# A change to a kernel

A Trainium2 kernel in raw Bass. Each change is traced through the code before it is run; then its result is given, and at the end why.

## The inputs

From the reference program:

~~~python
D_MODEL = 1024
BATCH = 1
SEQ = 256
DEPTH = 2
CHUNK = 64
N_MIXERS = 3
ROPE_THETA = 500000.0
EPS = 1e-6
NEG = -1e30
SWA_HEADS = 16
SWA_KV_HEADS = 2
SWA_HEAD_DIM = 64
SWA_WINDOW = 128
SWA_WINDOW_CHUNKS = SWA_WINDOW // CHUNK
SWA_ROT_DIM = SWA_HEAD_DIM // 4
SWA_QKV_DIM = (SWA_HEADS + 2 * SWA_KV_HEADS) * SWA_HEAD_DIM
SSM_D_INNER = 2 * D_MODEL
SSM_HEAD_DIM = 64
SSM_HEADS = SSM_D_INNER // SSM_HEAD_DIM
SSM_GROUPS = 8
SSM_STATE = 128
SSM_CONV = 4
SSM_BLOCK = CHUNK
SSM_CONV_DIM = SSM_D_INNER + 2 * SSM_GROUPS * SSM_STATE
SSM_IN_DIM = SSM_D_INNER + SSM_CONV_DIM + SSM_HEADS
MLA_HEADS = 16
MLA_Q_RANK = 768
MLA_KV_RANK = 256
MLA_NOPE_DIM = 64
MLA_ROPE_DIM = 32
MLA_V_DIM = 64
MLA_Q_BLOCK = 128
MLA_DOWN_DIM = MLA_Q_RANK + MLA_KV_RANK + MLA_ROPE_DIM
D_FF = 3584
N_EXPERTS = 8
TOP_K = 2
kernel_name = 'hybrid_swa_ssd_mla_moe_trunk'
~~~

The reference program's inputs, by name, type and shape:

~~~text
x: float32 [1, 256, 1024]
positions: int32 [1, 256]
ln_mix: float32 [2, 1024]
ln_ffn: float32 [2, 1024]
ln_final: float32 [1024]
swa_w_qkv: float32 [1, 1024, 1280]
swa_b_qkv: float32 [1, 1280]
swa_sinks: float32 [1, 16]
swa_w_o: float32 [1, 1024, 1024]
ssm_w_in: float32 [1, 1024, 6176]
ssm_conv_w: float32 [1, 4, 4096]
ssm_conv_b: float32 [1, 4096]
ssm_dt_bias: float32 [1, 32]
ssm_a_log: float32 [1, 32]
ssm_d: float32 [1, 32]
ssm_norm: float32 [1, 2048]
ssm_w_out: float32 [1, 2048, 1024]
mla_w_down: float32 [0, 1024, 1056]
mla_q_norm: float32 [0, 768]
mla_kv_norm: float32 [0, 256]
mla_w_uq: float32 [0, 768, 1536]
mla_w_ukv: float32 [0, 256, 2048]
mla_w_o: float32 [0, 1024, 1024]
ffn_w_gu: float32 [1, 1024, 7168]
ffn_w_down: float32 [1, 3584, 1024]
moe_w_router: float32 [1, 1024, 8]
moe_w_gu: float32 [1, 8, 1024, 7168]
moe_w_down: float32 [1, 8, 3584, 1024]
~~~

## The kernel

This version passes the check below. Parts that the changes do not touch are left out, as marked.

~~~python
import math
from contextlib import ExitStack
import numpy as np
import concourse.bass as bass
from concourse import mybir
ALU = mybir.AluOpType
ACT = mybir.ActivationFunctionType
F32 = mybir.dt.float32
F32R = mybir.dt.float32r
I32 = mybir.dt.int32
BF16 = mybir.dt.bfloat16
AXX = mybir.AxisListType.X
AXXY = mybir.AxisListType.XY
P = 128
T = 256
TT = T // P
# ... lines 17 to 20 left out
HEADS, KV, HD = 16, 2, 64
# ... lines 22 to 30 left out
DI = 2 * D
KI = DI // P
G, REP, N = 8, 4, 128
SH = G * REP
CONV = 4
# ... lines 36 to 44 left out
ROUNDS = -(-T // SMALL)
# ... lines 46 to 64 left out
def expert_ring():
    places, at, size = [], FIRST_LAP[0] * FF, len(FIRST_LAP) * FF
    for i in range(ROUND_CHUNKS):
        if i < len(FIRST_LAP):
            places.append(FIRST_LAP[i] * FF)
            continue
# ... lines 71 to 77 left out
def build(nc, x, positions, ln_mix, ln_ffn, ln_final, swa_w_qkv, swa_b_qkv, swa_sinks, swa_w_o,
# ... lines 79 to 86 left out
    with ctx:
# ... lines 88 to 109 left out
        for c in range(KI // 2):
# ... lines 111 to 114 left out
        GR0, SO0, MOE0 = Z0 + 8, Z0 + 8 + 2 * G, Z0 + 8 + 2 * G + KI // 2
# ... lines 116 to 138 left out
        cwT = masks[:, 3].rearrange("p (j c) -> p j c", j=CONV)
# ... lines 140 to 142 left out
        vT = sb("vT", [P, P])
# ... lines 144 to 181 left out
        hT_hi, hT_lo, hT, ring, w_hi = phase(
            HT_AT, hT_hi=((KD, T), F32R), hT_lo=((KD, T), F32R), hT=((KD, T), F32), ring=((RING, SLOT), F32),
            w_hi=((SPLIT, SLOT), F32R))
        _, _, decay_mov, decay_stat, after, ident_r, w_lo = phase(
            HT_AT, under_hT_hi=((KD, T), F32), under_hT_lo=((KD, T), F32), decay_mov=((TT, REP, P), F32R),
            decay_stat=((2, 3, P), F32R), after=((P,), F32R), ident_r=((P,), F32R), w_lo=((RING, SLOT), F32R))
        qkv, kd, qT, kT, vmid, prob, pT, oT_hi, bias_q1, mask_pair = phase(
            qkv=((TT, QKV), F32), kd=((TT, KV, 2, HD), F32), qT=((PAIRS, T), F32), kT=((KV, T), F32),
            vmid=((KV * HD,), F32), prob=((TT, HEADS, P), F32), pT=((HEADS, P), F32),
            oT_hi=((PAIRS, T), F32R), bias_q1=((512,), F32), mask_pair=((2 * CH,), BF16))
        oT_lo, = phase(oT_lo=((PAIRS, T), F32R))
# ... lines 193 to 201 left out
        f_hT_hi, f_hT_lo = phase(f_hT_hi=((KF, T), F32R), f_hT_lo=((KF, T), F32R))
        f_sg, f_hh = xs[:, 0].rearrange("p (t n) -> p t n", t=TT), xs[:, 1].rearrange("p (t n) -> p t n", t=TT)
        z, = phase(z=((G, TT, 256), F32))
        U, = phase(28160, U=((4, T + 3), F32))
        acc, Xdt, arg, yg_T, sq_acc, XC_last = phase(
            32768, acc=((4, T), F32), Xdt=((TT, REP * 64), F32), arg=((3, REP, P), F32), yg_T=((2, T), F32),
            sq_acc=((2, T), F32), XC_last=((4, T), F32))
        XC = [xs[:, 0].rearrange("p (a b) -> p a b", b=T), xs[:, 1].rearrange("p (a b) -> p a b", b=T), XC_last]
        dtw, = phase(58368, dtw=((KD, SH), F32))
        yT_hi, yT_lo = phase(yT_hi=((KI, T), F32R), yT_lo=((KI, T), F32R))
        skip = rt[:, 10]
        dt_parts = acc[:, 0]
# ... lines 214 to 216 left out
        raw_hT, = phase(raw_hT=((KD, T), F32))
        ffn_gain, logits_T, cmp8, sel_first = phase(
            3 * 4 * sum(w for _, w in SETS), ffn_gain=((D,), F32), logits_T=((T,), F32), cmp8=((2, TT, E * E), F32),
# ... lines 220 to 222 left out
        of_head, of_group, fold = part_masks[:, 8:8 + REP], part_masks[:, 16:16 + G], part_masks[:, 32:32 + SH]
        bank = [ctx.enter_context(nc.psum_tensor(f"bank{i}", [P, 512], F32)) for i in range(8)]
# ... lines 225 to 236 left out
        def quad_of(q):
            return slice(q * QUAD, (q + 1) * QUAD)
# ... lines 239 to 248 left out
        def down_at(b, q):
            if b == 0:
                return quad_of(q // 2), slice(q % 2 * 512, (q % 2 + 1) * 512)
            return quad_of(2), slice(q * 256, (q + 1) * 256)
# ... lines 253 to 262 left out
        def tiles_of(s):
            return slice(SETS[s][0] // P, SETS[s][0] // P + BLOCKS * SETS[s][1] // P)
# ... lines 265 to 285 left out
        c_sums, c_sumsT, c_parts, c_stat, c_abx, c_exp0 = map(
            sem, ("c_sums", "c_sumsT", "c_parts", "c_stat", "c_abx", "c_exp0"))
        c_proj, c_u, c_pad, c_conv, c_xc, c_xT, c_cb, c_abc, c_xd, c_exp, c_m, c_y, c_yadd = map(
            sem, ("c_proj", "c_u", "c_pad", "c_conv", "c_xc", "c_xT", "c_cb", "c_abc", "c_xd",
                  "c_exp", "c_m", "c_y", "c_yadd"))
        c_gated, c_sq, c_norm, c_var, c_sqrt, c_yTsb = map(
            sem, ("c_gated", "c_sq", "c_norm", "c_var", "c_sqrt", "c_yTsb"))
# ... lines 293 to 304 left out
        hT_his, hT_los, o_los, f_This, c_yThi = map(sem, ("hT_his", "hT_los", "o_los", "f_This", "c_yThi"))
        block = ctx.enter_context(nc.Block())
        @block.sync
        def _(sp):
            sp.dma_start(gains0[0:16, :], ln_mix.rearrange("l (k p) -> (l k) p", p=P)).then_inc(gains0_loaded, 16)
            for n in range(SO0):
                if n == 2:
                    for t in range(TT):
                        sp.dma_start(pos_i[:, t:t + 1], positions[0, t * P:(t + 1) * P].unsqueeze(1)
# ... lines 314 to 317 left out
            def expert_load(e, i):
# ... lines 319 to 321 left out
                else:
                    rows = slice(DOWN_ROWS * P * (c - GU_CHUNKS), DOWN_ROWS * P * (c - GU_CHUNKS + 1))
# ... lines 324 to 332 left out
            with sp.Fori(0, rounds) as it:
# ... lines 334 to 339 left out
                sp.wait_ge(c_abx, G)
# ... lines 341 to 346 left out
                sp.wait_ge(c_y, G)
                sp.wait_ge(c_yThi, KI)
                sp.wait_ge(c_yTsb, KI)
# ... lines 350 to 366 left out
        def _(pool_e):
# ... lines 368 to 398 left out
            for p, rank in enumerate(RANK_AT):
# ... lines 400 to 407 left out
            for g in range(G):
                pool_e.wait_ge(c_yTsb, 2 * g + 2)
                pool_e.tensor_tensor(yg_T, yg_T, yg_T, ALU.mult)
                pool_e.drain()
                pool_e.tensor_tensor(sq_acc, sq_acc, yg_T, ALU.add).then_inc(c_sq, 1)
                pool_e.drain()
        @block.scalar
        def _(act):
            for t, loaded in enumerate((x0_loaded, x1_loaded)):
# ... lines 417 to 432 left out
            def ahead(n):
                while split[0] <= min(n, MOE0 - 1):
                    m = split[0]
                    act.wait_ge(slot_loaded[m % RING], loads_until(m))
                    if m >= SPLIT:
                        act.wait_ge(chunk_used, m - SPLIT + 1)
                    if SO0 <= m + RING - SPLIT < MOE0:
                        dense_load(act, m + RING - SPLIT)
                    w = sum(p[3] * p[1] for p in stream[m])
                    act.activation(w_hi[:, m % SPLIT, 0:w], ring[:, m % RING, 0:w], ACT.Copy).then_inc(hi_ready, 1)
                    split[0] += 1
# ... lines 444 to 448 left out
            def norm_hi(q, pieces=range(4)):
                for i in pieces:
                    act.wait_ge(hT_done, 4 * q + i + 1)
                    part = (slice(None), slice((i % 2) * 4, (i % 2) * 4 + 4), slice((i // 2) * P, (i // 2 + 1) * P))
                    act.activation(hT_hi[part], hT[part], ACT.Copy).then_inc(hT_his, 1)
# ... lines 454 to 471 left out
            act.activation(root_table[:, 7:8], ident[:, 7:8], ACT.Exp)
            ahead(6)
            def heads_T(part):
                if part == 0:
                    act.wait_ge(qkT_mm, 1)
                    act.activation(kT.rearrange("p a (t n) -> p t a n", t=TT),
                                   bank[0][:].rearrange("p (t a n) -> p t a n", t=TT, a=KV), ACT.Copy).then_inc(qkT_sb, 1)
                for t in range(TT):
                    act.wait_ge(qkT_mm, 2 + 2 * part + t)
                    act.activation(qT[:, 4 * part:4 * part + 4, t * P:(t + 1) * P],
                                   bank[6 + t][:].rearrange("p (a b) -> p a b", b=P), ACT.Copy).then_inc(qkT_sb, 1)
            def exponentials(part, t):
                act.wait_ge(sm_sub, 2 * part + t + 1)
                act.activation(of_part(t, 2, part), of_part(t, 2, part), ACT.Exp)
                for p in range(2):
                    for i in range(4):
                        s = p * PAIRS + 4 * part + i
                        ins = act.activation(prob[:, t, s], bank[S_BANKS[part, t][p]][:, i * P:(i + 1) * P], ACT.Exp,
                                             scale=HD ** -0.5, bias=sm[:, t, 1, s:s + 1],
                                             accum_out=sm[:, t, 3, s:s + 1])
                ins.then_inc(sm_exp, 1)
            def weights_T(part, t):
                if part == 1:
                    act.wait_ge(o_mm, t + 1)
                for p in range(2):
                    act.wait_ge(pT_mm, 4 * part + 2 * t + p + 1)
                    s = p * PAIRS + 4 * t
                    act.activation(pT[:, s:s + 4, :], bank[S_BANKS[part, t][p]][:].rearrange("p (a b) -> p a b", b=P),
                                   ACT.Copy).then_inc(pT_sb, 1)
            def heads_out(part, t):
                act.wait_ge(o_mm, 2 * part + t + 1)
                act.activation(oT_hi[:, 4 * part:4 * part + 4, t * P:(t + 1) * P],
                               bank[O_BANK[part, t]][:].rearrange("p (a b) -> p a b", b=P), ACT.Copy).then_inc(o_sb, 1)
# ... lines 505 to 533 left out
            for j in range(NJ + 1):
                for b in range(TT):
                    if j < NJ:
# ... lines 537 to 540 left out
                        act.activation(f_sg[:, b], bank[b][:], ACT.Silu, scale=inv_of(1)[:, b:b + 1]).then_inc(f_silu, 1)
                    else:
                        ahead(FDN0 + 1)
                if j >= 1:
                    for b in range(TT):
                        act.wait_ge(f_T, 2 * (j - 1) + b + 1)
                        act.activation(f_hT_hi[:, 4 * (j - 1):4 * j, b * P:(b + 1) * P],
                                       bank[4 + b][:].rearrange("p (a b) -> p a b", b=P),
                                       ACT.Copy).then_inc(f_This, 1)
# ... lines 550 to 554 left out
            ahead(Z0 + 1)
            act.wait_ge(h_done, 8)
            norm_hi(2, (2, 3))
            square(2, 1)
            ahead(Z0 + 2)
            norm_root(2)
            act.wait_ge(inv_ready, 2)
            act.wait_ge(bc_loaded, 4 * 16)
            act.activation(dts[:, 5, 0:SH], alog[:], ACT.Exp).then_inc(c_ea, 1)
            ahead(Z0 + 3)
            act.wait_ge(c_nabs, 1)
            act.activation(dts[:, 2], dts[:, 1], ACT.Exp).then_inc(c_e, 1)
            act.wait_ge(c_u1, 1)
            act.activation(dts[:, 4], dts[:, 3], ACT.Ln).then_inc(c_ln, 1)
            for n in range(4):
                for t in range(TT):
                    i = 2 * n + t
                    ahead(Z0 + 2 * n + 3)
                    if n == 3:
                        act.wait_ge(hn_done, t + 1)
                        act.wait_ge(chunk_used, Z0 + 7 + t)
                        act.activation(hT_hi[:, 4 * t:4 * t + 4], hT[:, 4 * t:4 * t + 4], ACT.Copy).then_inc(hn_hi, 1)
                    act.wait_ge(*((c_z, n + 1), (chunk_used, Z0 + 2 * n + 2))[t])
                    act.activation(z[:, 2 * n:2 * n + 2, t], bank[i % 4][:].rearrange("p (g c) -> p g c", g=2),
                                   ACT.Silu, scale=inv_of(2)[:, t:t + 1]).then_inc(c_zs, 1)
            ahead(GR0 + 3)
            act.wait_ge(c_pad, 1)
            def decay_exponentials(g):
                act.wait_ge(c_abc, g + 1)
                act.activation(arg[:, 0], bank[4][:].rearrange("p (r t) -> p r t", r=REP), ACT.Exp
                               ).then_inc(c_exp0, 1)
                act.activation(arg[:, 1], bank[3][:].rearrange("p (r t) -> p r t", r=REP), ACT.Exp
                               ).then_inc(c_exp0, 1)
# ... lines 588 to 593 stand in the diff
                    ahead(SO0 + 1)
                if s < G:
                    for i in range(2):
                        act.wait_ge(*((c_proj, s + 1), (chunk_used, GR0 + 2 * s + 2))[i])
                        if s >= 1:
                            act.wait_ge(c_xc, 4 * s)
                        for a in (2 * i, 2 * i + 1):
                            act.activation(acc[:, a], bank[i][:, (a % 2) * T:(a % 2 + 1) * T], ACT.Copy,
                                           scale=cwT[:, CONV - 1, tiles[a]:tiles[a] + 1])
                        if s >= 1:
                            act.wait_ge(c_conv, s)
                        act.activation(U[:, 2 * i:2 * i + 2, 3:], bank[i][:].rearrange("p (a b) -> p a b", b=T),
                                       ACT.Copy).then_inc(c_u, 1)
# ... lines 607 to 615 stand in the diff
                    if s >= 3:
                        act.wait_ge(c_cb, s - 2)
                        act.wait_ge(c_yadd, s - 2)
                    for i, ct in enumerate(tiles):
                        act.activation(XC[s % 3][:, i], acc[:, i], ACT.Silu,
                                       bias=vT[:, 48 + ct:49 + ct]).then_inc(c_xc, 1)
                    ahead(GR0 + 2 * s + 4)
                if s >= G:
# ... lines 624 to 639 stand in the diff
            load_roots(3)
            act.wait_ge(h_done, 10)
            square(3, 0)
            for i in range(4):
                act.wait_ge(xT_mm, 12 + i + 1)
                part = (slice(None), slice((i % 2) * 4, (i % 2) * 4 + 4), slice((i // 2) * P, (i // 2 + 1) * P))
                act.activation(raw_hT[part], bank[4 + i][:].rearrange("p (a b) -> p a b", b=P), ACT.Copy).then_inc(raw_T, 1)
            act.wait_ge(r_mm, 4)
            act.activation(logits_T, bank[0][0:96 + E, 0:T], ACT.Copy).then_inc(r_sb, 1)
            act.wait_ge(chunk_used, MOE0)
            act.dma_start(ffn_gain, ln_ffn[1].partition_broadcast(P)).then_inc(ffn_gain_loaded, 16)
            square(3, 1)
            act.wait_ge(var_done, 4)
            act.activation(st[:, 3, 4:6], st[:, 3, 2:4], ACT.Sqrt).then_inc(sqrt_done, 1)
            act.activation(root_table[:, 5:6], ident[:, 5:6], ACT.Exp)
            act.wait_ge(r_max, 1)
            act.activation(rt[:, 2], rt[:, 1], ACT.Exp).then_inc(r_exp, 1)
            for k in range(KD):
                act.wait_ge(first_mm, FIRST_DONE[k])
                ins = act.activation(xgT[:, k, 0:SMALL], first_rows[k], ACT.Copy, scale=vT[:, 24 + k:25 + k])
                if k % 4 == 3:
                    ins.then_inc(xg_sb, 1)
            act.sem_inc(y_act, 6)
            act.activation(root_table[:, 6:7], ident[:, 6:7], ACT.Silu)
            act.sem_inc(gain_loaded, 16)
            act.wait_ge(r_rounds, 1)
            rounds = act.value_load(rounds_i[0:1, 0:1], min_val=1, max_val=ROUNDS)
            def expert(it, p):
                rows, at = rows_of(p + 1), hidden_banks(p)
                if p == 0:
                    act.wait_ge(gain_loaded, it * 16 + 16)
                for i, (s, b) in enumerate(at):
# ... lines 672 to 678 left out
                for i in range(2):
                    act.wait_ge(xg_mm, it * (2 * E) + (2 * p + i + 1))
                    act.activation(xgT[:, 4 * i:4 * i + 4, 0:rows],
                                   bank[ROWS[i]][:, 0:4 * CAP].rearrange("p (a n) -> p a n", a=4)[:, :, 0:rows],
                                   ACT.Copy).then_inc(xg_sb, 1)
# ... lines 684 to 686 left out
                for b in range(GROUPS[p] - 1):
# ... lines 688 to 693 left out
                    for q in (2, 3):
                        rows_at, columns = down_at(b, q)
                        act.activation(yg[rows_at, columns], bank[DOWN[b]][quad_of(q), 0:columns.stop - columns.start],
                                       ACT.Copy).then_inc(y_act, 1)
# ... lines 698 to 708 left out
        def _(pe):
# ... lines 710 to 713 left out
            def part(pair, *at):
                return tuple(v[(slice(None), *at)] for v in pair)
# ... lines 716 to 718 left out
            def turn(b, n):
                for i in range(n):
                    pe.matmul(bank[b][:, 0:P], ident[:], ident[:], start=True, stop=True)
            pe.sem_inc(round_free, 1)
            pe.wait_ge(ident_ready, 1)
            turn(1, 6)
# ... lines 725 to 740 left out
            def half_product(n, half, t, w, stat, o, start, stop):
                wv = part(chunk(n, w), slice(0, 4))
                for k in range(4):
                    ins = product(o, part(stat, 4 * half + k, slice(t * P, (t + 1) * P)), part(wv, k),
# ... lines 745 to 751 left out
            turn(1, 6)
# ... lines 753 to 788 left out
            def scores(part, t):
                pe.wait_ge(qkT_sb, 3 * part + 2 + t if part == 0 else 5)
                banks = [bank[S_BANKS[part, t][p]] for p in range(2)]
                if t == 0:
                    for o in banks:
                        pe.matmul(o[0:CH, :].rearrange("p (i b k) -> p i b k", i=4, b=2)[:, :, 1, :], one_row,
                                  hidden_key.unsqueeze(2).to_broadcast([1, 4, CH]), start=True, stop=True)
                for i in range(4):
                    pair = 4 * part + i
                    for c in (2 * t, 2 * t + 1):
                        half = c % 2
                        keys = {0: ((0, 1),), 1: ((0, 2),), 2: ((2, 1), (1, 1)), 3: ((2, 2),)}[c]
                        for b, (kc, n) in enumerate(keys):
                            for p, o in enumerate(banks):
                                r = slice(p * HD, (p + 1) * HD)
# ... lines 804 to 904 left out
            def times_rows(n, stat, c, k_tiles, tiles=range(TT)):
                have(n + c)
                wv = chunk(n + c, D)
                for k in range(2):
                    for t in tiles:
                        for i in range(2):
                            ins = product(bank[2 * t + i][:], part(stat, 2 * c + k, slice(t * P, (t + 1) * P)),
                                          part(wv, k, slice(512 * i, 512 * (i + 1))), c == 0 and k == 0,
# ... lines 913 to 934 left out
            for k in range(KD):
                q = 32 * (k % 4)
                ins = pe.matmul(bank[6][q:q + SH, 0:T], dtw[:, k, :], hT[:, k, :], start=(k < 4), stop=(k >= 4),
# ... lines 938 to 940 left out
            def dt_by_token():
                pe.wait_ge(c_dt_sb, 1)
                for t in range(TT):
                    ins = pe.matmul(bank[6][:, T + t * SH:T + (t + 1) * SH], dt_parts[:, t * P:(t + 1) * P], fold,
                                    start=True, stop=True)
                ins.then_inc(c_dt, 1)
            for n in range(1, 4):
                if n >= 2:
                    pe.wait_ge(c_zs, 2 * n - 2)
                if n == 2:
                    pe.wait_ge(inv_ready, 2)
                    for t in range(TT):
                        ins = pe.matmul(bank[5][:, t * P:(t + 1) * P], inv_of(2)[:, t:t + 1].to_broadcast([P, P]), ident[:],
# ... lines 954 to 965 left out
            for b in range(3):
                ins = pe.transpose(bank[6][:, b * P:(b + 1) * P], arg[:, 0, b], ident[:])
            ins.then_inc(c_sumsT, 1)
            def z_transposes(g):
                if g >= 1:
                    pe.wait_ge(c_gated, g)
                for k in range(2):
                    for t in range(TT):
                        pe.transpose(bank[7][:, k * T + t * P:k * T + (t + 1) * P],
                                     z[:, g, t, k * P:(k + 1) * P], ident[:])
            def out_product(c, tiles=range(TT)):
                pe.wait_ge(c_yTsb, 2 * c + 2)
                return times_rows(SO0, (yT_hi, yT_lo), c, KI, tiles)
            def cross_decay(g):
                pe.wait_ge(c_exp0, 2 * g + 1)
                pe.matmul(bank[4][:], decay_stat[:, g % 2, 2], decay_mov[:, 1], start=True, stop=True).then_inc(c_abx, 1)
            for s in range(G + 2):
                if s < G:
                    for half in range(2):
                        if half == 1 and s >= 2:
                            cross_decay(s - 2)
                        have(GR0 + 2 * s + half)
                        if s == 0:
                            pe.wait_ge(hn_lo, half + 1)
                        wv = chunk(GR0 + 2 * s + half, 512)
                        for i in range(4):
                            if s >= 1 and half == 0 and i % 2 == 0:
                                pe.wait_ge(c_u, 2 * s - 1 + i // 2)
                            for k in range(4):
                                ins = product(bank[i // 2][:, (i % 2) * T:(i % 2 + 1) * T],
                                              part(wv, k, slice(i * P, (i + 1) * P)), part(hTs, 4 * half + k),
                                              half == 0 and k == 0 and i % 2 == 0,
                                              half == 1 and k == 3 and i % 2 == 1)
# ... lines 999 to 1012 stand in the diff
                    pe.wait_ge(c_m, g + 1)
                    if g >= 1:
                        pe.wait_ge(c_yadd, g)
                    for pair in range(2):
                        heads = [(r, bank[6][r % 2 * 64:r % 2 * 64 + 64, pair * T:(pair + 1) * T])
                                 for r in (2 * pair, 2 * pair + 1)]
                        for r, o in heads:
                            pe.matmul(o.rearrange("p (b n) -> p b n", b=2), Xdt[:, 0, r * 64:(r + 1) * 64],
                                      arg[:, 0:3:2, r], start=True, stop=False)
                        for r, o in heads:
# ... lines 1023 to 1028 stand in the diff
                        pe.wait_ge(c_exp, g)
                    else:
                        pe.wait_ge(c_zs, 8)
                    pe.wait_ge(c_stat, g + 1)
                    for t in range(TT):
                        pe.matmul(bank[4 - t][:], after, ident_r.unsqueeze(1).to_broadcast([P, REP, P]),
                                  start=True, stop=False)
                        ins = pe.matmul(bank[4 - t][:], decay_stat[:, g % 2, t], decay_mov[:, t], start=False, stop=True)
                    ins.then_inc(c_abc, 1)
                    pe.wait_ge(c_xc, 4 * (g + 1))
                    if g >= 1:
                        pe.wait_ge(c_xd, g)
                    for t in range(TT):
                        for i in range(2):
                            ins = pe.transpose(bank[2][:, t * T + i * P:t * T + (i + 1) * P],
                                               XC[g % 3][:, i, t * P:(t + 1) * P], ident[:])
                    ins.then_inc(c_xT, 1)
                    B_, C_ = XC[g % 3][:, 2], XC[g % 3][:, 3]
                    pe.matmul(bank[5][:, 0:T], B_[:, 0:P], C_, start=True, stop=True)
                    pe.matmul(bank[5][:, T:T + P], B_[:, P:T], C_[:, P:T], start=True,
                              stop=True).then_inc(c_cb, 1)
                if s == G:
                    pe.wait_ge(c_xd, G)
                    pe.wait_ge(c_exp0, 2 * G)
                    for c in range(3):
                        out_product(c, (1,))
                        if c == 0:
                            cross_decay(G - 1)
            for c in (3, 4):
                out_product(c)
            out_product(5)
            pe.wait_ge(c_sq, G)
            for t in range(TT):
# ... lines 1062 to 1065 left out
            out_product(6, (0,))
            out_product(7, (0,)).then_inc(so_first, 1)
            out_product(6, (1,))
            pe.wait_ge(h_done, 10)
            raw_transposes(0)
            out_product(7, (1,))
# ... lines 1072 to 1086 left out
            for t in range(TT):
                ins = pe.matmul(bank[0][:, T + t * E:T + (t + 1) * E], logits_T[:, t * P:(t + 1) * P],
                                fold[0:96 + E, 0:E], start=True, stop=True)
            ins.then_inc(r_logit, 1)
            turn(2, 8)
# ... lines 1092 to 1098 left out
            turn(2, 6)
# ... lines 1100 to 1109 left out
            def expert(it, p):
# ... lines 1111 to 1122 left out
                def rows_of_tokens():
                    pe.wait_ge(gates_ready, 1)
                    for of, b in ((slots, DOWN[0]), (gates, DOWN[1])):
                        for i in range(2):
                            for t in range(TT):
                                at = slice(i * T + t * P, i * T + (t + 1) * P)
                                ins = pe.matmul(bank[b][:, at], of[:, i, t:t + 1].to_broadcast([P, P]), ident[:],
# ... lines 1130 to 1138 left out
                def up_or_gate(c, passed, free=None):
                    k, at = c % KD, hidden_banks(p)
                    have_e(c)
                    for i, (s, b) in enumerate(at):
# ... lines 1143 to 1213 left out
        def _(dve):
# ... lines 1215 to 1235 left out
            def norm(q, gain_at):
# ... lines 1237 to 1240 left out
                for t in range(TT):
                    for k in (0, 4):
                        dve.wait_ge(xT_mm, 4 * q + 2 * t + k // 4 + 1)
                        dve.tensor_tensor(hT[:, k:k + 4, t * P:(t + 1) * P],
                                          bank[4 + 2 * t + k // 4][:].rearrange("p (a b) -> p a b", b=P),
                                          vT[:, gain_at + k:gain_at + k + 4].unsqueeze(2).to_broadcast([P, 4, P]),
# ... lines 1247 to 1251 left out
            def norm_lo(q, i):
                dve.wait_ge(hT_his, 4 * q + i + 1)
                part = (slice(None), slice((i % 2) * 4, (i % 2) * 4 + 4), slice((i // 2) * P, (i // 2 + 1) * P))
                dve.tensor_tensor(hT_lo[part], hT[part], hT_hi[part].bitcast(F32), ALU.subtract).then_inc(hT_los, 1)
            split = [0]
            def ahead(n):
                while split[0] <= min(n, MOE0 - 1):
                    m = split[0]
                    dve.wait_ge(hi_ready, m + 1)
                    w = sum(p[3] * p[1] for p in stream[m])
                    dve.tensor_tensor(w_lo[:, m % RING, 0:w], ring[:, m % RING, 0:w],
                                      w_hi[:, m % SPLIT, 0:w].bitcast(F32), ALU.subtract).then_inc(lo_ready, 1)
                    split[0] += 1
            def piece(i):
                return (slice(None), slice((i % 2) * 4, (i % 2) * 4 + 4), slice((i // 2) * P, (i // 2 + 1) * P))
            def raw_gain(q, i, gain_at):
                dve.wait_ge(xT_mm, 4 * q + i + 1)
                k = gain_at + 4 * (i % 2)
                dve.tensor_tensor(hT[piece(i)], bank[4 + i][:].rearrange("p (a b) -> p a b", b=P),
                                  vT[:, k:k + 4].unsqueeze(2).to_broadcast([P, 4, P]), ALU.mult).then_inc(hT_done, 1)
            dve.wait_ge(gains0_T, 1)
            dve.tensor_copy(vT[:, 0:16], bank[0][:, 0:16]).then_inc(gains0_sb, 1)
# ... lines 1274 to 1303 left out
            for i, quarter in ((0, 0.0), (1, 0.25)):
                f = slice(i * NF, (i + 1) * NF)
# ... lines 1306 to 1309 left out
            dve.tensor_scalar(trig[:, 1], trig[:, 1], 12582912.0, None, ALU.subtract)
# ... lines 1311 to 1322 left out
            dve.tensor_copy(vT[:, 16:80], bank[7][:, 0:64])
            dve.tensor_copy(cwT.rearrange("p a b -> p (a b)"), bank[7][:, P:2 * P]).then_inc(vec_sb, 1)
            ahead(4)
            def rope(head, n):
                v = qkv[:, :, head * HD:(head + n) * HD].rearrange("p t (h d) -> p t h d", d=HD)
                t1, t2 = v[:, :, :, 0:NF], v[:, :, :, NF:2 * NF]
                sn = trig[:, 3, :, 0:NF].unsqueeze(2).to_broadcast([P, TT, n, NF])
                cs = trig[:, 3, :, NF:].unsqueeze(2).to_broadcast([P, TT, n, NF])
                tmp = rtmp[:, 0:4 * TT * n * NF].rearrange("p (a t h f) -> p a t h f", a=4, t=TT, f=NF)
                for i, (a, b) in enumerate(((t1, cs), (t2, sn), (t2, cs), (t1, sn))):
                    dve.tensor_tensor(tmp[:, i], a, b, ALU.mult)
                dve.drain()
                dve.tensor_tensor(t1, tmp[:, 0], tmp[:, 1], ALU.subtract)
# ... lines 1336 to 1340 left out
            for t in range(TT):
                dve.tensor_copy(kd[:, t], qkv[:, t, HEADS * HD:(HEADS + KV) * HD].rearrange("p (a d) -> p a d", a=KV)
                                .unsqueeze(2).to_broadcast([P, KV, 2, HD]))
# ... lines 1344 to 1356 left out
            dve.tensor_tensor(rw[:], rw[:], vT[:, 24:32].unsqueeze(2).to_broadcast([P, KD, E]),
                              ALU.mult).then_inc(rwg_ready, 1)
            scale = HD ** -0.5
            def largest(part, t):
# ... lines 1361 to 1367 left out
                dve.scalar_tensor_tensor(of_part(t, 1, part), of_part(t, 0, part), -scale, less, ALU.mult, ALU.min)
                dve.drain()
                dve.tensor_tensor(of_part(t, 2, part), of_part(t, 1, part), less, ALU.subtract).then_inc(sm_sub, 1)
            def normed(part, t):
# ... lines 1372 to 1376 left out
                for p in range(2):
                    s = p * PAIRS + 4 * part
                    dve.tensor_tensor(prob[:, t, s:s + 4], prob[:, t, s:s + 4],
                                      sm[:, t, 3, s:s + 4].unsqueeze(2).to_broadcast([P, 4, P]),
                                      ALU.mult).then_inc(p_ready, 1)
            def out_lo(part, t):
                dve.wait_ge(o_sb, 2 * part + t + 1)
                at = (slice(None), slice(4 * part, 4 * part + 4), slice(t * P, (t + 1) * P))
                dve.tensor_tensor(oT_lo[at], bank[O_BANK[part, t]][:].rearrange("p (a b) -> p a b", b=P),
                                  oT_hi[at].bitcast(F32), ALU.subtract).then_inc(o_los, 1)
# ... lines 1387 to 1436 left out
            dve.tensor_reduce(of_head, ident[:].rearrange("p (j r) -> p r j", r=REP), AXX, ALU.add)
# ... lines 1438 to 1442 left out
            dve.tensor_scalar(skip, of_pair[:, 0], top, None, ALU.mult)
            dve.drain()
            dve.scalar_tensor_tensor(skip, of_pair[:, 1], bot, skip, ALU.mult, ALU.add)
            def f_lo(j):
                for b in range(TT):
                    dve.wait_ge(f_This, 2 * j + b + 1)
                    part = (slice(None), slice(4 * j, 4 * j + 4), slice(b * P, (b + 1) * P))
                    dve.tensor_tensor(f_hT_lo[part], bank[4 + b][:].rearrange("p (a b) -> p a b", b=P),
                                      f_hT_hi[part].bitcast(F32), ALU.subtract).then_inc(f_Tsb, 1)
# ... lines 1452 to 1482 left out
            dve.memset(U[:, :, 0:3], 0.0).then_inc(c_pad, 1)
            dve.wait_ge(c_dt_parts, 4)
            dve.tensor_copy(dt_parts, bank[6][:, 0:T]).then_inc(c_dt_sb, 1)
# ... lines 1486 to 1488 left out
            by_t = [dts[:, i].rearrange("p (t h) -> p t h", t=TT) for i in range(12)]
            for t in range(TT):
                dve.scalar_tensor_tensor(by_t[0][:, t], bank[6][:, T + t * SH:T + (t + 1) * SH], inv_of(2)[:, t:t + 1], dtb[:],
# ... lines 1492 to 1517 left out
            dve.scalar_tensor_tensor(by_t[8], by_t[9], -1.0,
                                     dts[:, 5, 0:SH].unsqueeze(1).to_broadcast([P, TT, SH]), ALU.mult,
# ... lines 1520 to 1522 left out
            for half in range(2):
                dve.tensor_tensor(hT[:, 4 * half:4 * half + 4], hT[:, 4 * half:4 * half + 4],
                                  bank[5][:, 0:T].unsqueeze(1).to_broadcast([P, 4, T]), ALU.mult).then_inc(hn_done, 1)
            ahead(GR0)
            dve.wait_ge(c_acol, 1)
            dve.tensor_copy(acol[:, 0:2 * SH], bank[7][:, 0:2 * SH])
            dve.drain()
            dve.tensor_tensor(acol[:, 2 * SH:3 * SH], acol[:, 0:SH], bank[7][:, 2 * SH:3 * SH], ALU.subtract)
            dve.drain()
            sums = acol[:, 0:3 * SH].rearrange("p (b h) -> p b h", b=3).unsqueeze(2).to_broadcast([P, 3, 4, SH])
            dve.tensor_copy(arg[:, 0, 0:3].rearrange("p b (q h) -> p b q h", q=4), sums).then_inc(c_sums, 1)
            for half in range(2):
                dve.wait_ge(hn_hi, half + 1)
                dve.tensor_tensor(hT_lo[:, 4 * half:4 * half + 4], hT[:, 4 * half:4 * half + 4],
                                  hT_hi[:, 4 * half:4 * half + 4].bitcast(F32), ALU.subtract).then_inc(hn_lo, 1)
            ahead(GR0 + 1)
            def decay_parts():
                dve.drain()
                dve.wait_ge(c_sumsT, 1)
                whole = bank[6][:, 0:3 * P].rearrange("p (b s) -> p b s", b=3)
                left = arg[:, 1, 0:3]
                dve.tensor_copy(decay_stat[:, 1], whole)
                dve.drain()
                rounded = decay_stat[:, 1].bitcast(F32)
                dve.tensor_tensor(left, whole, rounded, ALU.subtract)
                dve.drain()
                dve.tensor_scalar(left, left, lower, None, ALU.mult)
                dve.drain()
                dve.scalar_tensor_tensor(left, rounded, upper, left, ALU.mult, ALU.add)
                dve.drain()
                dve.tensor_copy(ident_r, ident[:])
                dve.tensor_scalar(after, tri_lt, -float(2 ** 100), None, ALU.mult)
                dve.tensor_scalar(decay_of, left, bot, top, ALU.mult, ALU.add)
                dve.tensor_scalar(arg[:, 2, 0:TT], left[:, 0:TT], top, not_bot, ALU.mult, ALU.add)
                dve.drain()
                dve.tensor_tensor(decay_mov, arg[:, 2, 0:TT].unsqueeze(2).to_broadcast([P, TT, REP, P]),
                                  of_head.unsqueeze(1).unsqueeze(3).to_broadcast([P, TT, REP, P]),
                                  ALU.mult).then_inc(c_parts, 1)
# ... lines 1561 to 1623 stand in the diff
            dve.wait_ge(c_norm, 1)
            dve.tensor_copy(st[:, 4, 0:2], bank[6][:, 0:2])
            dve.drain()
            i = root(4, DI, st[:, 4], c_var, c_sqrt, 1, 1)
            for t in range(TT):
                dve.wait_ge(*((so_first, 1), (chunk_used, SO0 + KI // 2))[t])
                for n in range(2):
                    hh = h[:, t, 512 * n:512 * (n + 1)]
                    dve.scalar_tensor_tensor(hh, bank[2 * t + n][:], i[:, t:t + 1], hh, ALU.mult,
                                             ALU.add).then_inc(h_done, 1)
            r2 = [rt[:, i] for i in range(16)]
            r3 = [rt[:, i].rearrange("p (t e) -> p t e", t=TT) for i in range(16)]
            dve.wait_ge(r_logit, 1)
            dve.tensor_copy(r2[0], bank[0][:, T:T + TT * E])
            dve.drain()
            c = [cmp8[:, i].rearrange("p t (e j) -> p t e j", e=E) for i in range(2)]
            lj = r3[0].unsqueeze(2).to_broadcast([P, TT, E, E])
            le = r3[0].unsqueeze(3).to_broadcast([P, TT, E, E])
            dve.tensor_tensor(c[0], lj, le, ALU.is_gt)
            dve.tensor_tensor(c[1], lj, le, ALU.is_equal)
            dve.drain()
            dve.wait_ge(sq_done, 8)
            variance(D, st[:, 3], var_done)
            dve.tensor_tensor(c[1], c[1], jlt[:].unsqueeze(1).to_broadcast([P, TT, E, E]), ALU.mult)
            dve.drain()
            dve.tensor_tensor(c[0], c[0], c[1], ALU.add)
            dve.drain()
            dve.tensor_reduce(r3[3], c[0], AXX, ALU.add)
            dve.drain()
            dve.tensor_scalar(r2[5], r2[3], 1.5, None, ALU.is_lt).then_inc(r_sel, 1)
            inv = inverse(st[:, 3], sqrt_done, 4)
            dve.wait_ge(column_ready, 1)
            dve.wait_ge(r_cnt, 1)
# ... lines 1657 to 1670 left out
            dve.tensor_tensor(rank_is, key.unsqueeze(1).to_broadcast([P, E, E]), key.unsqueeze(2).to_broadcast([P, E, E]),
                              ALU.is_gt)
            dve.tensor_tensor(r3[1], r3[0], rt[:, 7, 0:TT].unsqueeze(2).to_broadcast([P, TT, E]), ALU.subtract)
            dve.drain()
            dve.tensor_reduce(rank, rank_is, AXX, ALU.add)
            dve.tensor_tensor(r3[1], r3[1], inv.unsqueeze(2).to_broadcast([P, TT, E]), ALU.mult).then_inc(r_max, 1)
# ... lines 1677 to 1682 left out
            dve.tensor_tensor(r3[6], place, small.unsqueeze(1).to_broadcast([P, TT, E]), ALU.add)
# ... lines 1684 to 1695 left out
            dve.tensor_tensor(rank_is, rank.unsqueeze(2).to_broadcast([P, E, E]), rank_at[:].unsqueeze(1).to_broadcast([P, E, E]),
                              ALU.is_equal)
            dve.tensor_tensor(r3[13], r3[6], small.unsqueeze(1).to_broadcast([P, TT, E]), ALU.add)
            dve.drain()
            dve.tensor_tensor(taken, rank_is.rearrange("p e j -> p j e"), number[:].unsqueeze(1).to_broadcast([P, E, E]),
                              ALU.mult)
            dve.tensor_tensor(based, rank_is, base_at[:].unsqueeze(1).to_broadcast([P, E, E]), ALU.mult)
# ... lines 1703 to 1711 left out
            dve.tensor_tensor(r3[14], r3[13], small.unsqueeze(1).to_broadcast([P, TT, E]), ALU.add)
            dve.tensor_tensor(r3[9], place, base.unsqueeze(1).to_broadcast([P, TT, E]), ALU.add)
# ... lines 1714 to 1716 left out
            dve.tensor_tensor(r3[6], r3[6], step.unsqueeze(1).to_broadcast([P, TT, E]), ALU.mult)
# ... lines 1718 to 1720 left out
            dve.tensor_tensor(by_choice[:], choice[:], r3[6].unsqueeze(1).to_broadcast([P, 2, TT, E]), ALU.mult)
# ... lines 1722 to 1733 left out
            dve.tensor_tensor(by_choice[:], choice[:], r3[4].unsqueeze(1).to_broadcast([P, 2, TT, E]), ALU.mult)
# ... lines 1735 to 1737 left out
            dve.tensor_tensor(gates[:], gates[:], rt[:, 8, 0:TT].unsqueeze(1).to_broadcast([P, 2, TT]),
# ... lines 1739 to 1760 left out
            def shares_of(p):
                own, shares = slice(0, rows_of(p)), shares_T.rearrange("p t n -> p (t n)")
                for i, to in enumerate((shares, second_share)):
# ... lines 1764 to 1822 left out
def kernel(**inputs):
# ... lines 1824 to 1832 left out
    args["out"] = nc.dram_tensor("out", (1, T, D), F32, kind="ExternalOutput").ap()
# ... lines 1834 to 1836 left out
~~~

## The check

Each version is built for the chip and then run in the instruction-level simulator with its race detector on. The run must end, and the outputs must be finite and agree with the reference within bounds. A version can fail by a data race, a semaphore race, a deadlock, NaN or inf, wrong values, a read of memory that it has not written, or a refusal by the build. The simulator fills memory that was never written with NaN and refuses most reads of bytes that still belong to an earlier tile.

## Change 1, to the kernel above

~~~diff
--- before.py
+++ after.py
@@ -588,6 +588,14 @@
                 if g + 1 < G:
                     act.activation(decay_stat[:, (g + 1) % 2], decay_of, ACT.Copy,
                                    scale=of_group[:, g + 1:g + 2]).then_inc(c_stat, 1)
+            def cross_exponentials(g):
+                act.wait_ge(c_abx, g + 1)
+                act.activation(arg[:, 2], bank[4][:].rearrange("p (r t) -> p r t", r=REP), ACT.Exp).then_inc(c_exp, 1)
+            def y_hi(g):
+                act.wait_ge(c_gated, g + 1)
+                for k in range(2):
+                    act.activation(yT_hi[:, 2 * g + k], yg_T[:, k], ACT.Copy,
+                                   scale=vT[:, 32 + 2 * g + k:33 + 2 * g + k]).then_inc(c_yThi, 1)
             for s in range(G + 2):
                 tiles = (2 * s, 2 * s + 1, KI + s, KI + G + s)
                 if s == G - 1:
@@ -607,9 +615,12 @@
                     if s == 0:
                         act.wait_ge(c_parts, 1)
                         act.activation(decay_stat[:, 0], decay_of, ACT.Copy, scale=of_group[:, 0:1]).then_inc(c_stat, 1)
-                    ahead(GR0 + 2 * s + (3 if s < G - 1 else 4))
+                    ahead(GR0 + 2 * s + 3)
                     if s >= 1:
                         decay_exponentials(s - 1)
+                    if s == G - 1:
+                        cross_exponentials(G - 2)
+                        y_hi(G - 3)
                     if s == 0:
                         ahead(GR0 + 4)
                     act.wait_ge(c_conv, s + 1)
@@ -624,16 +635,10 @@
                     ahead(SO0 + 2 * (s - G + 1))
                 if s == G:
                     decay_exponentials(G - 1)
-                g = s - 2
-                if g >= 0:
-                    act.wait_ge(c_gated, g + 1)
-                    for k in range(2):
-                        act.activation(yT_hi[:, 2 * g + k], yg_T[:, k], ACT.Copy,
-                                       scale=vT[:, 32 + 2 * g + k:33 + 2 * g + k]).then_inc(c_yThi, 1)
-                g = s - 1
-                if 0 <= g < G:
-                    act.wait_ge(c_abx, g + 1)
-                    act.activation(arg[:, 2], bank[4][:].rearrange("p (r t) -> p r t", r=REP), ACT.Exp).then_inc(c_exp, 1)
+                if s >= 2 and s != G - 1:
+                    y_hi(s - 2)
+                if 1 <= s <= G and s != G - 1:
+                    cross_exponentials(s - 1)
             ahead(MOE0 - 1)
             act.wait_ge(c_var, 1)
             act.activation(st[:, 4, 4:6], st[:, 4, 2:4], ACT.Sqrt).then_inc(c_sqrt, 1)
@@ -999,14 +1004,10 @@
                             if i == 3 or (i == 1 and half == 1):
                                 ins.then_inc((c_proj, chunk_used)[i // 2], 1)
                 if s == G:
+                    cross_decay(G - 2)
                     pe.wait_ge(c_u, 2 * G)
-                    for c in range(3):
-                        if c == 2:
-                            pe.wait_ge(c_exp0, 2 * G - 2)
-                            turn(3, 18)
+                    for c in range(2):
                         out_product(c, (0,))
-                        if c == 0:
-                            cross_decay(G - 2)
                 g = s - 2
                 if g >= 0:
                     z_transposes(g)
@@ -1023,6 +1024,8 @@
                             ins = pe.matmul(o[:, P:T], Xdt[:, 1, r * 64:(r + 1) * 64], arg[:, 1, r],
                                             start=False, stop=True)
                     ins.then_inc(c_y, 1)
+                if s == G:
+                    out_product(2, (0,))
                 g = s - 1
                 if 0 <= g < G:
                     if g >= 1:
@@ -1561,63 +1564,77 @@
             ahead(GR0 + 3)
             decay_parts()
             dve.wait_ge(c_zs, 8)
+            def convolution(s):
+                dve.wait_ge(c_u, 2 * s + 2)
+                for tap in range(CONV - 1):
+                    for i, ct in enumerate((2 * s, 2 * s + 1, KI + s, KI + G + s)):
+                        ins = dve.scalar_tensor_tensor(acc[:, i], U[:, i, tap:tap + T], cwT[:, tap, ct:ct + 1],
+                                                       acc[:, i], ALU.mult, ALU.add)
+                    if tap < CONV - 2:
+                        dve.drain()
+                ins.then_inc(c_conv, 1)
+            def gated(g):
+                dve.wait_ge(c_y, g + 1)
+                if g >= 1:
+                    dve.wait_ge(c_sq, g)
+                for k in range(2):
+                    ins = dve.scalar_tensor_tensor(yg_T[:, k], XC[g % 3][:, k], skip[:, 2 * g + k:2 * g + k + 1],
+                                                   bank[6][:, k * T:(k + 1) * T], ALU.mult, ALU.add)
+                ins.then_inc(c_yadd, 1)
+                dve.drain()
+                dve.tensor_tensor(yg_T, yg_T, bank[7][:].rearrange("p (k n) -> p k n", k=2),
+                                  ALU.mult).then_inc(c_gated, 1)
+            def weighted(g):
+                hs = slice(g * REP, (g + 1) * REP)
+                dve.wait_ge(c_xT, g + 1)
+                if g >= 1:
+                    dve.wait_ge(c_y, g)
+                for t in range(TT):
+                    xt = bank[2][:, t * T:(t + 1) * T].rearrange("p (r c) -> p r c", r=REP)
+                    ins = dve.tensor_tensor(Xdt[:, t].rearrange("p (r c) -> p r c", r=REP), xt,
+                                            by_t[9][:, t, hs].unsqueeze(2).to_broadcast([P, REP, 64]), ALU.mult)
+                ins.then_inc(c_xd, 1)
+                dve.wait_ge(c_cb, g + 1)
+                cb = bank[5][:, 0:3 * P].rearrange("p (b c) -> p b c", b=3)
+                for b, of in ((0, 0), (1, 2)):
+                    dve.wait_ge(c_exp0, 2 * g + b + 1)
+                    dve.tensor_tensor(arg[:, b], arg[:, b], cb[:, of].unsqueeze(1).to_broadcast([P, REP, P]),
+                                      ALU.mult)
+            def y_lo(g):
+                dve.wait_ge(c_yThi, 2 * g + 2)
+                for k in range(2):
+                    dve.scalar_tensor_tensor(yT_lo[:, 2 * g + k], yg_T[:, k],
+                                             vT[:, 32 + 2 * g + k:33 + 2 * g + k],
+                                             yT_hi[:, 2 * g + k].bitcast(F32), ALU.mult,
+                                             ALU.subtract).then_inc(c_yTsb, 1)
+            def crossed(g):
+                dve.wait_ge(c_exp, g + 1)
+                cb = bank[5][:, P:2 * P].unsqueeze(1).to_broadcast([P, REP, P])
+                dve.tensor_tensor(arg[:, 2], arg[:, 2], cb, ALU.mult).then_inc(c_m, 1)
             for s in range(G + 2):
                 if s == G - 1:
                     ahead(SO0 + 1)
+                    gated(s - 2)
+                    weighted(s - 1)
+                    crossed(s - 1)
+                    convolution(s)
+                    dve.drain()
+                    y_lo(s - 2)
+                    ahead(GR0 + 2 * s + 4)
+                    continue
                 if s < G:
-                    dve.wait_ge(c_u, 2 * s + 2)
-                    for tap in range(CONV - 1):
-                        for i, ct in enumerate((2 * s, 2 * s + 1, KI + s, KI + G + s)):
-                            ins = dve.scalar_tensor_tensor(acc[:, i], U[:, i, tap:tap + T], cwT[:, tap, ct:ct + 1],
-                                                           acc[:, i], ALU.mult, ALU.add)
-                        if tap < CONV - 2:
-                            dve.drain()
-                    ins.then_inc(c_conv, 1)
-                    ahead(GR0 + 2 * s + (3 if s < G - 1 else 4))
-                if s >= G:
+                    convolution(s)
+                    ahead(GR0 + 2 * s + 3)
+                else:
                     ahead(SO0 + 2 * (s - G + 1))
-                g = s - 2
-                if 0 <= g < G:
-                    dve.wait_ge(c_y, g + 1)
-                    if g >= 1:
-                        dve.wait_ge(c_sq, g)
-                    for k in range(2):
-                        ins = dve.scalar_tensor_tensor(yg_T[:, k], XC[g % 3][:, k], skip[:, 2 * g + k:2 * g + k + 1],
-                                                       bank[6][:, k * T:(k + 1) * T], ALU.mult, ALU.add)
-                    ins.then_inc(c_yadd, 1)
-                    dve.drain()
-                    dve.tensor_tensor(yg_T, yg_T, bank[7][:].rearrange("p (k n) -> p k n", k=2),
-                                      ALU.mult).then_inc(c_gated, 1)
-                g = s - 1
-                if 0 <= g < G:
-                    hs = slice(g * REP, (g + 1) * REP)
-                    dve.wait_ge(c_xT, g + 1)
-                    if g >= 1:
-                        dve.wait_ge(c_y, g)
-                    for t in range(TT):
-                        xt = bank[2][:, t * T:(t + 1) * T].rearrange("p (r c) -> p r c", r=REP)
-                        ins = dve.tensor_tensor(Xdt[:, t].rearrange("p (r c) -> p r c", r=REP), xt,
-                                                by_t[9][:, t, hs].unsqueeze(2).to_broadcast([P, REP, 64]), ALU.mult)
-                    ins.then_inc(c_xd, 1)
-                    dve.wait_ge(c_cb, g + 1)
-                    cb = bank[5][:, 0:3 * P].rearrange("p (b c) -> p b c", b=3)
-                    for b, of in ((0, 0), (1, 2)):
-                        dve.wait_ge(c_exp0, 2 * g + b + 1)
-                        dve.tensor_tensor(arg[:, b], arg[:, b], cb[:, of].unsqueeze(1).to_broadcast([P, REP, P]),
-                                          ALU.mult)
-                g = s - 2
-                if g >= 0:
-                    dve.wait_ge(c_yThi, 2 * g + 2)
-                    for k in range(2):
-                        dve.scalar_tensor_tensor(yT_lo[:, 2 * g + k], yg_T[:, k],
-                                                 vT[:, 32 + 2 * g + k:33 + 2 * g + k],
-                                                 yT_hi[:, 2 * g + k].bitcast(F32), ALU.mult,
-                                                 ALU.subtract).then_inc(c_yTsb, 1)
-                g = s - 1
-                if 0 <= g < G:
-                    dve.wait_ge(c_exp, g + 1)
-                    cb = bank[5][:, P:2 * P].unsqueeze(1).to_broadcast([P, REP, P])
-                    dve.tensor_tensor(arg[:, 2], arg[:, 2], cb, ALU.mult).then_inc(c_m, 1)
+                if s >= 2:
+                    gated(s - 2)
+                if 1 <= s <= G:
+                    weighted(s - 1)
+                if s >= 2:
+                    y_lo(s - 2)
+                if 1 <= s <= G:
+                    crossed(s - 1)
                 if s < G:
                     ahead(GR0 + 2 * s + 4)
             ahead(MOE0 - 1)
~~~

### Trace

1. The hunks, in order.
   - ACT helpers: `cross_exponentials(g)` (c_abx, bank 4, arg[:,2], c_exp) and `y_hi(g)` (c_gated, yg_T, yT_hi, c_yThi).
   - ACT loop: the early split is now `ahead(GR0 + 2 * s + 3)` for every s. At s=7, `cross_exponentials(6)` and `y_hi(5)` run before the c_conv wait.
   - ACT tail: the same helpers, skipped at s=7.
   - PE at s=8: `cross_decay(6)` comes first, two early `out_product` calls remain, and the c_exp0 wait and `turn(3,18)` (bank 3) are gone.
   - PE: `out_product(2,(0,))` moves after the y matmuls of g=6.
   - DVE: the loop is cut into helpers, and s=7 gets its own order: gated, weighted, crossed, convolution, drain, y_lo.

2. Index coverage. ACT tail y_hi runs at s=2..6, 8 and 9, giving g=0..4, 6 and 7; g=5 comes at s=7 through `y_hi(G - 3)`. cross_exponentials runs at s=1..6 and 8, giving g=0..5 and 7; g=6 comes at s=7. On DVE, gated and y_lo cover 0..4, then 5 at s=7, then 6 and 7. weighted and crossed cover 0..5, then 6, then 7. convolution covers 0..6, then 7. Each g occurs once and in ascending order, so c_exp, c_yThi, c_yTsb, c_m and c_conv keep their old counts.

3. First and middle trips. At s=0 DVE runs convolution(0), ahead(GR0+3), ahead(GR0+4). At s=4 it runs convolution(4), ahead, gated(2), weighted(3), y_lo(2), crossed(3), ahead. That is the old sequence. ACT at s=4 ends with y_hi(2) then cross_exponentials(3), also the old order.

4. ACT at s=7: can it block for ever at `act.wait_ge(c_abx, g + 1)` with value 7? The seventh c_abx is PE's `cross_decay(G - 2)`, now the first work at s=8, behind c_exp0>=13. decay_exponentials(6) on ACT, just before, gives 13 and 14. It waits c_abc 7, from PE s=7 with g=6. PE needs for that c_m 6 (DVE s=6), c_exp 6 (ACT s=6) and c_stat 7 (decay_exponentials(5)). To finish s=7 PE also needs c_xc 28 and c_xd 6, both from s=6. PE therefore reaches s=8 without anything ACT has postponed. Had `cross_decay(6)` stayed behind `out_product(0,(0,))`, it would also have waited for SO0's halves; it no longer does. The wait is met.

5. ACT `y_hi(5)` then waits c_gated 6. DVE s=7 runs `ahead(SO0 + 1)`, which needs hi_ready SO0+2; GR0+2G = SO0 and the ACT `ahead` calls before this point reach GR0+17 = SO0+1. gated(5) waits c_y 6 (PE s=7) and c_sq 5, which Pool gives after c_yTsb 10, that is y_lo(4) at s=6. c_gated 6 arrives without ACT's later work.

6. DVE s=7 onward. weighted(6): c_xT 7, c_y 6, c_cb 7, c_exp0 13 and 14, all shown reachable. crossed(6): c_exp 7 from step 4. convolution(7): c_u 16, incremented by ACT before decay_exponentials(6). y_lo(5): c_yThi 12, from y_hi(5). `ahead(GR0 + 2 * s + 4)` is SO0+2 and needs hi_ready SO0+3, which ACT gives after the XC copies; those wait c_conv 8, issued by convolution(7) before this ahead. No cycle.

7. Does PE `out_product(2,(0,))` deadlock on chunk SO0+2? It comes after y(6), which needs c_m 7 (crossed(6)), c_yadd 6 and c_gated 6. ACT's ahead(SO0+2) needs chunk_used SO0+3-SPLIT. SPLIT's value is left out, but the passing version made the same call before decay_exponentials(6), when PE could not have passed s=7, and chunk_used after s=7 is no lower now. The two earlier products need only SO0 and SO0+1, and c_yTsb 2 and 4. The have() body is left out, but these are its only visible inputs. This closes on the counts.

8. The removed `pe.wait_ge(c_exp0, 2 * G - 2)` protected bank 3 from the dummy matmuls. The next bank 3 write is the g=7 decay matmul, behind `pe.wait_ge(c_exp, g)` with 7. cross_exponentials(6) follows the bank 3 read in ACT's queue, which the Trainium skill's PSUM page describes as strict FIFO. Independently, c_m 7 has DVE behind it, which waited c_exp0 14 in weighted(6) before crossed(6). Bank 3 is free, and turn left no value that anything reads: the g=7 decay matmul starts with start=True.

9. Bank 4: `cross_decay(6)` overwrites it after c_exp0 13, the exponential that reads it. The g=7 write waits c_exp 7, after the second read. Banks 0 and 1: the first out_product follows c_u 16, and the acc copies reading those banks sit earlier in ACT's queue. Bank 5: the g=7 B/C matmuls overwrite it after c_m 7, past both DVE readers. Bank 2 has c_xd 7. Banks 6 and 7 have c_yadd 6 and c_gated 6 before y(6) and the z transposes. Moving out_product(2) between y(6) and the g=7 work only adds accumulation into banks 0 and 1, so no other open group has its has_written bits cleared.

10. Memory overlays: does moving y_lo(5) or y_hi(5) hit live bytes? If `phase` without an offset starts at 0 (its body is left out), yT_hi is bytes 0..16384 and yT_lo 16384..32768. U spans 28160 to 28160+4*259*4 = 32304. yT_lo tile 11 is 27648..28672 and overlaps U. y_lo(5) writes tiles 10 and 11. In the new order convolution(7), the last reader of U, goes first, and `dve.drain()` stands between. ACT's last U write is covered by c_u 16. The overlap is therefore ordered.

11. yT_hi under the same assumption lies over z: z[g] is 2048 bytes at 2048*g, and so are tiles 2g and 2g+1. y_hi(5) follows c_gated 6, which follows c_y 6, which follows z_transposes(5) on PE. The early move does not pass a z[5] reader.

12. Buffers in the changed order. arg[:,2] is written by ACT after c_abx 7, and PE read it in y(5) earlier in its queue. DVE multiplies it after c_exp 7. acc: ACT writes it before c_u 16, convolution(7) has drains between taps, and the Silu waits c_conv 8. XC[7%3=1] was g=4's; c_cb 5 and c_yadd 5 guard it. yg_T: gated(6) waits c_sq 6, which Pool gives after y_lo(5), itself after y_hi(5). Same-engine DVE reads of fresh data: y_lo(5) reads yg_T only after c_yThi, which hangs on c_gated.

13. s=8 and s=9. PE g=7: c_exp 7, c_stat 8 from decay_exponentials(6), c_xc 32 from ACT s=7, c_xd 7. ACT s=8: c_abc 8, c_gated 7 (gated(6) after c_y 7), then c_abx 8, which PE issues after c_xd 8 and c_exp0 16; weighted(7) and decay_exponentials(7) give those without c_abx 8. At s=9, c_m 8 leads to y(7), gated(7), y_hi(7) and y_lo(7). All drains out.

14. Operands are the old ones inside functions: ACT reads PSUM and SBUF, DVE has at most one PSUM tensor input, and every name used is defined before its call in the printed lines.

15. The riskiest new access is y_lo(5) into yT_lo tile 11 over U, closed by convolution(7) before it and the added `dve.drain()`. The riskiest wait is c_abx 7, closed by `cross_decay(G - 2)` at the head of PE's s=8. No fault remains in the printed lines, so the forecast is a pass, with the left-out values of SPLIT and RING as the residue.

Verdict before the run: it passes the check (chance of passing: 88 in 100).

### Result

The version passed the check. It also gave the right result on a Trainium2 chip.

## Why change 1 passed

A near version failed with a data race:

~~~text
RaceCondition: Single-core race (core 0)
WRITE(yT_lo) without proper synchronization with prior op READ(U) which is DVE instruction #438, but this WRITE is only synchronized with DVE instructions through #437.
Prior Instruction I-11427 : DVE TensorScalarPtr out=[dt.float32@acc_set:[[1024, 128], [1, 256]]] in=[dt.float32@U_set+2:[[1036, 128], [1, 256]], dt.float32@masks_set+462:[[512, 128], [1, 1]], dt.float32@acc_set:[[1024, 128], [1, 256]]] op0=AluOpType.mult reverse0=False op1=AluOpType.add reverse1=False apply_transpose=False is_tensor_scalar_addr=False is_scalar_tensor_tensor=True is_tensor_tensor_scan=False negate_second_output=False 
[cut]
~~~

From that version to this one:

~~~diff
--- before.py
+++ after.py
@@ -1619,4 +1619,5 @@
                     crossed(s - 1)
                     convolution(s)
+                    dve.drain()
                     y_lo(s - 2)
                     ahead(GR0 + 2 * s + 4)
~~~

The riskiest place is the new DVE order at s=7. `convolution(s)` is followed by `y_lo(s - 2)`, and the two share bytes. With yT_hi placed at 0 (the `phase` body is left out), yT_lo starts at 16384. Its tile 11 is 27648..28672, while U starts at 28160. y_lo(5) writes tiles 10 and 11.

The added `dve.drain()` keeps this right. The near version differs only by lacking it. Its message names a WRITE(yT_lo) against a READ(U) at `U_set+2`, stride 1036: tap 2 of row 0, bytes 28168..29192, which overlap tile 11.

y_lo's own wait, `dve.wait_ge(c_yThi, 2 * g + 2)`, cannot cover that read. ACT issues y_hi(5) before its `c_conv` wait, so c_yThi 12 does not depend on convolution(7). Drains between taps cover only taps 0 and 1, which likely explains "through #437".

Before the change, gated(5) stood between convolution(7) and y_lo(5), and its `dve.drain()` ordered them. The new order moves gated(5) ahead.

The deciding rule comes from the message: DVE program order alone does not order this overwrite after the read. What the near version does on a chip was not run.

The trace in hindsight. The forecast was right. Step 10 decided it: it computed tile 11 as 27648..28672 against U at 28160..32304 and closed the overlap with `dve.drain()`; the near version's message confirms both the overlap and the need for the drain.

One clause of step 7 is false: it says that in the passing version the PE "could not have passed s=7" before decay_exponentials(6). Nothing in the PE's s=7 waits for that call, as step 4 itself shows, so the PE could enter s=8 and run `out_product(0, (0,))` before it stopped at `cross_decay(G - 2)`. The clause does not change the outcome.

Step 7 rests on SPLIT and on the `have` body, both left out, and steps 10 and 11 on the `phase` body. The pass settles the doubt in step 7 for this build, and the message bears out step 10's placement. The reordered waits of steps 4 to 6 and 13 met no deadlock in the simulator, and the chip run gave the right result.

To carry over. When blocks on one engine are reordered, list the drains inside the block that moved away and check whether a later write, here into memory overlaid on the convolution's input, relied on one of them. A semaphore that the writer waits on helps only if its chain includes the last read.
